# A change to a kernel

A Trainium2 kernel in raw Bass. Each change is traced through the code before it is run; then its result is given, and at the end why.

## The inputs

From the reference program:

~~~python
D_MODEL = 1024
BATCH = 1
SEQ = 256
DEPTH = 1
CONV_A_WIDTH = 512
CONV_A_K = 3
DN_HEADS = 8
DN_DK = 128
DN_DV = 128
DN_CONV_K = 5
CHUNK = 64
DN_QK = DN_HEADS * DN_DK
DN_VW = DN_HEADS * DN_DV
N_BRANCH = 2
D_FF = 2816
N_MOD = 9
EPS = 1e-6
SPLIT_SIZES = (
    CONV_A_WIDTH,
    CONV_A_WIDTH,
    CONV_A_WIDTH,
    2 * DN_QK + DN_VW,
    DN_VW,
    4 * DN_HEADS,
    N_BRANCH * D_MODEL,
)
IN_COLS = sum(SPLIT_SIZES)
SPLIT_OFFSETS = tuple(int(v) for v in np.cumsum(SPLIT_SIZES)[:-1])
DEPTH_2 = 2
N_MIXERS = 2
N_ATTN_LAYERS = (DEPTH_2 + 1) // 2
N_MLSTM_LAYERS = DEPTH_2 // 2
DA_HEADS = 8
DA_HEAD_DIM = 64
DA_V_DIM = 2 * DA_HEAD_DIM
DA_PROJ = 3 * DA_HEADS * 2 * DA_HEAD_DIM
Q_BLOCK = 128
REL_BUCKETS = 32
REL_MAX_DIST = 128
ML_HEADS = 4
ML_V_DIM = D_MODEL // ML_HEADS
ML_QK_DIM = ML_V_DIM // 2
ML_CHUNK = 64
CONV_WIDTH = 4
ML_QK_WIDTH = 2 * ML_HEADS * ML_QK_DIM
ML_V_WIDTH = ML_HEADS * ML_V_DIM
D_FF_2 = 4 * D_MODEL
_drawn_inputs = setup_inputs
def setup_inputs(seed=0):
    out = dict(first_inputs(seed))
    for name, value in second_inputs(seed + 1).items():
        if name != "x":
            out[name + "_2"] = value
    return out
def setup_inputs(seed=0):
    import zlib
    import numpy as np
    out = dict(_drawn_inputs(seed))
    spreads = {}
    factors = {'norm_ffn1': 4.169,
     'dn_norm': 8.0,
     'norm_ffn2': 7.014,
     'attn_lambda_q1_2': 8.0,
     'mlstm_norm_2': 2.844,
     'mlstm_b_i_2': 64.0,
     'mlstm_conv_b_2': 33.446,
     'mlstm_head_norm_2': 3.848}
    for name, (base, spread) in spreads.items():
        noise = np.random.default_rng([zlib.crc32(name.encode()), seed]).standard_normal(out[name].shape)
        drawn = base * np.exp(spread * noise) if base else spread * noise
        out[name] = __import__('jax').numpy.asarray(drawn.astype(out[name].dtype))
    for name, factor in factors.items():
        out[name] = (out[name] * factor).astype(out[name].dtype)
    return out
~~~

## The kernel

This version passes the check below. Parts that the changes do not touch are left out, as marked.

~~~python
from contextlib import ExitStack
import concourse.bass as bass
import numpy as np
from concourse import mybir
F32 = mybir.dt.float32
F32R = mybir.dt.float32r
ALU = mybir.AluOpType
ACT = mybir.ActivationFunctionType
AX = mybir.AxisListType
P = 128
S = 256
D = 1024
# ... lines 13 to 19 left out
CH = 64
HG = 4
# ... lines 22 to 40 left out
    same = (half[:, None] == half[None, :])
# ... lines 42 to 60 left out
    at, cols = {}, 0
    for k, v in parts.items():
        at[k] = (cols, v.shape[1])
# ... lines 64 to 78 left out
    after = np.where(k[None, :] >= q[:, None], 0.0, NEG)
# ... lines 80 to 83 left out
    at, cols = {}, 0
    for n, v in parts.items():
        at[n] = (cols, v.shape[1])
# ... lines 87 to 90 left out
        self.engine, self.sem, self.n = engine, sem, 0
# ... lines 92 to 97 left out
        self.engine, self.sem, self.n = engine, sem, {}
# ... lines 99 to 101 left out
class Plan:
    def __init__(self):
        self.slab, self.slabs, self.loads, self.sums, self.key = {}, [], [], {}, []
        self.uses, self.due = [0, 0, 0, 0], []
        self.shared, self.seen = {}, {0: 0, 1: 0, 10: 0}
    def weight(self, key, w, k0, nk, col, wide=False):
# ... lines 108 to 110 left out
        self.slabs.append((w, k0, nk, col, wide))
# ... lines 112 to 127 left out
        self.sums[key] = (b, self.uses[at] if at else self.uses[0] // 2)
# ... lines 129 to 140 left out
    def bank(self, *key):
        return self.sums[key]
def make_plan(A):
# ... lines 144 to 154 left out
    def columns(name, w, n, col=0):
# ... lines 156 to 218 left out
    for part in range(2):
        for j in range(2):
            plan.weight(("ao", part, j), A["attn_w_out_2"][0], 4 * part, 4, 2 * j * SLAB, True)
            plan.group("ao", part, j, 0)
            plan.group("ao", part, j, 1)
# ... lines 224 to 262 left out
def build(nc, A, out):
# ... lines 264 to 272 left out
    with ctx:
# ... lines 274 to 333 left out
        ktm = at("ktm", [P, 2, HG, P], F32, dl)
        vtm = at("vtm", [P, 2, HG, P], F32, dl + 4 * KB)
        decb = at("decb", [P, 4, HG, CH], F32, dl + 8 * KB)
        dec = at("dec", [P, 4, HG, CH], F32, dl + 12 * KB)
        st = at("st", [P, 2, HG, P], F32, dl + 8 * KB)
        bmat = at("bmat", [P, 4, HG, CH], F32, dl + 16 * KB)
        tmpc = at("tmpc", [P, 4, HG, CH], F32, dl + 20 * KB)
        oacc = at("oacc", [P, 2, HG, P], F32, dl + 20 * KB)
# ... lines 342 to 344 left out
        rr = at("rr", [P, HG, P], F32, dl + 24 * KB)
        vn = at("vn", [P, HG, P], F32, dl + 26 * KB)
# ... lines 347 to 349 left out
        vns = at("vns", [P, HG, P], F32, dl + 32 * KB)
        t3 = at("t3", [P, HG, P], F32, dl + 36 * KB)
        t1 = at("t1", [P, HG, P], F32, dl + 38 * KB)
        zs = [at("zs0", [P, HG, S], F32, dl + 40 * KB), at("zs1", [P, HG, S], F32, 92 * KB)]
        attm = at("attm", [P, 4, HG, CH], F32, 88 * KB)
# ... lines 355 to 390 left out
        nsq = at("nsq", [P, 2, S], F32, big + 55 * KB)
        ytm = [at(f"ytm{i}", [P, 2, S], F32, big + (57 + 2 * i) * KB) for i in range(2)]
        def row_at(p):
            return arow[4 if p == 13 else p % 2 + (2 if p in (14, 15) else 0)]
        def cs2(name):
            a, n = C2_at[name]
            return cst2[:, a - 384:a - 384 + n]
# ... lines 398 to 403 stand in the diff
        def s(name):
            if name not in SEM:
                SEM[name] = ctx.enter_context(nc.semaphore(name))
            return SEM[name]
        raw_loaded = [s(f"raw_loaded{r}") for r in range(SLOTS)]
        bank_free = {b: s(f"bank_free{b}") for b in (0, 1, 5, 6, 10, 13)}
# ... lines 410 to 415 left out
        TB, TX, TAB, TE, TG, TGN, TBN, TGS, TEG, TED, TES = range(11)
        TRK = TG
# ... lines 418 to 421 left out
        def pslice(ap, p):
            return ap[:, p * P:(p + 1) * P]
        def chunk(ap, c):
            o = (0, 2, 3, 1)[c] * CH
            return ap[:, o:o + CH]
        PAIR = [0, 1, 1, 0]
# ... lines 428 to 433 stand in the diff
            i = load_of[what]
            e.wait_ge(raw_loaded[i % SLOTS], 16 * (i // SLOTS) + 16)
            return i % SLOTS
        def raw_half(n, h):
            w, k0, nk, col, wide = plan.slabs[n]
            r = load_of[("weight", n)] % SLOTS
            if wide:
# ... lines 441 to 447 left out
        def low_ready(n, h):
            if h:
                return s("lo_ready1"), sum(raw_half(m, 1)[1] for m in range(n + 1))
            if by_pool(n):
                return s("lo_ready_pool"), by_gpsimd.index(n) + 1
            return s("lo_ready0"), by_vector.index(n) + 1
# ... lines 454 to 468 left out
        def _(sp):
            def load(i):
                kind, n = plan.loads[i]
                r = i % SLOTS
                if i >= SLOTS:
                    before, m = plan.loads[i - SLOTS]
                    if before == "ada":
                        p, a = divmod(m, 2)
                        if p in BY_VECTOR:
                            sp.wait_ge(s("row_sums"), 2 * BY_VECTOR.index(p) + a + 1)
                        else:
                            sp.wait_ge(s("ada_sums"), 2 * BY_TENSOR.index(p) + a + 1)
# ... lines 481 to 489 left out
                w, k0, nk, col, wide = plan.slabs[n]
                w = w.rearrange("(k p) n -> p k n", p=P)
                if wide:
# ... lines 493 to 496 left out
            for i in range(len(plan.loads)):
# ... lines 498 to 505 left out
                if 17 <= i < 21:
                    j, n = i - 17, ("a_log_fwd", "a_log_bwd", "dt_bias_fwd", "dt_bias_bwd")[i - 17]
                    sp.dma_start(abc[:, j, :], A[n].broadcast_to([P, HD])).then_inc(s("abc_in"), 16)
                if 21 <= i < 25:
                    j, n = i - 21, ("q1", "q2", "k1", "k2")[i - 21]
                    sp.dma_start(lamv[:, j, :], A[f"attn_lambda_{n}_2"].broadcast_to([P, 64])).then_inc(s("small_in"), 16)
# ... lines 512 to 519 left out
            for t in range(2):
                sp.wait_ge(s(f"y_ready{t}"), 2)
                cols = slice(t * 512, t * 512 + 512)
# ... lines 523 to 527 left out
        def _(pool):
            pool.memset(cpad, 0.0).then_inc(s("cpad_zero"), 1)
            for n in range(LAST + 1):
# ... lines 531 to 537 left out
                if plan.key[n][0] == "aqkv" and 4 <= AQKV.index(plan.key[n][1]) < 8:
                    if AQKV.index(plan.key[n][1]) == 4:
                        pool.wait_ge(s("first_rstd"), 1)
                    c = AQKV.index(plan.key[n][1]) - 4
# ... lines 542 to 548 left out
        def _(pe):
# ... lines 550 to 564 left out
            def mod_sums(p):
                if p in BY_VECTOR:
                    pe.wait_ge(s("row_sums"), 2 * BY_VECTOR.index(p) + 2)
# ... lines 568 to 575 left out
            def half(n, h, b, hl, first, last, ready=None, between={}):
                w, k0, nk, col, wide = plan.slabs[n]
                i = (2 * n + h) % HALVES
                sem, count = low_ready(n, h)
                ks = range(0, 4) if wide else kparts(nk)[h]
# ... lines 581 to 611 left out
            def u_ready(norm):
                return s("u_ready"), 8 * SPLIT.index(norm), 1
# ... lines 614 to 623 left out
            def squares(norm, tiles=(0, 1, 6, 7)):
                v = NORMS.index(norm)
# ... lines 626 to 744 left out
            def mixer():
# ... lines 746 to 768 left out
                follow.next("d_dp")
                columns("wb", 4, U, (s("yb_ready"), 0, 4))
                columns("wo", 4, (lambda k: mg_hl[:, k]), (s("mg_ready"), 0, 2), then="ffn2", pair=16)
            def gates():
                pe.wait_ge(s("wba_in"), 16)
                pe.wait_ge(s("uf_full"), 1)
                for p in range(2):
                    for side, rows in enumerate(SIDES):
# ... lines 777 to 794 left out
            def delta(hh, fill):
                H = [hh * HG + h for h in range(HG)]
                idn = cs("ident")
                if hh:
                    follow.next("d_dp")
                pe.wait_ge(s("silu_done"), 4 + 6 * hh)
                for p in range(2):
                    for h in range(HG):
                        for side in range(2):
# ... lines 804 to 806 left out
                            pe.matmul(bank(6)[SIDES[side], o:o + CH], kc, kc, start=True, stop=True)
                            mm = pe.matmul(bank(7)[SIDES[side], o:o + CH], kc, chunk(qkv[:, H[h], :], c),
# ... lines 809 to 817 left out
                follow.next("d_ap")
# ... lines 819 to 827 left out
                def over(rows, n):
                    return rows if n < 2 else SIDES[1 - SIDES.index(rows)]
                def pieces(b, left, right, into, out_of):
                    for q in range(2):
                        for h in range(HG):
                            for rows in SIDES:
                                for j in range(2):
# ... lines 835 to 839 left out
                                    if q == 1 and h == HG - 1 and rows == SIDES[1]:
# ... lines 841 to 843 left out
                follow.next("d_dp")
                for _ in range(2):
                    follow.next("d_ap")
                pieces(4, pcs, unit, stay, stay)
                fill("a5")
                follow.next("d_ap")
                pe.wait_ge(s("silu_done"), 6 + 6 * hh)
                turned(2, 2 * HD)
                follow.next("d_dp")
                for j in range(2):
                    follow.next("d_ap")
                for level in range(5):
                    if level:
                        for j in range(2):
                            follow.next("d_dp")
                    pieces(4, bmat, unit, over, stay)
                    if not level:
                        follow.next("d_dp")
                    pieces(6, amat, lambda rows, n, h: bmat[rows, n, h, :], over, stay)
                    fill(f"p{level}")
                    for j in range(2):
                        follow.next("d_ap")
                        follow.next("d_dp")
                    pieces(2, tmat, lambda rows, n, h: pcs[rows, n, h, :], stay, over)
                    fill(f"l{level}")
                for j in range(2):
                    follow.next("d_dp")
                for n in range(4):
                    p = PAIR[n]
                    fill(f"s{n}a")
                    if n:
                        for b, base in ((2, HD), (3, 0)):
                            follow.next("d_dp")
                            for h in range(HG):
                                for d in range(2):
                                    side = side_of(n, d)
                                    c = 3 - p if side else p
                                    mm = pe.matmul(bank(b)[SIDES[side], h * P:(h + 1) * P],
                                                   chunk(qkv[:, base + H[h], :], c), st[:, d, h, :],
                                                   start=True, stop=True)
# ... lines 884 to 908 stand in the diff
                    spread(1)
                fill("e")
                for p in range(2):
                    follow.next("d_dp")
                    for h in range(HG):
                        mm = pe.transpose(bank(2 + p)[:, h * P:(h + 1) * P], oacc[:, p, h, :], idn)
                    mm.then_inc(s("d_pd"), 1)
            def attention():
# ... lines 917 to 919 left out
                def scores(h):
# ... lines 921 to 923 left out
                    for blk, (o, n) in enumerate(((256, 128), (0, 256))):
                        for m in range(2):
                            r = slice(64 * m, 64 * m + 64)
# ... lines 927 to 959 left out
                def out_turned(part):
                    pe.wait_ge(s("a_on"), part + 1)
                    for h in range(4):
                        for t in range(2):
                            mm = pe.transpose(bank(OUT_BANKS[part][h // 2])[:, (h % 2) * S + t * P:(h % 2) * S + (t + 1) * P],
                                              otm[:, t, 4 * part + h, :], cs("ident"))
# ... lines 966 to 1023 left out
                for part in range(2):
                    for c in range(4):
                        b = open_bank("ao", part, c // 2, c % 2)
                        half(plan.slab[("ao", part, c // 2)], c % 2, b, lambda k: a_hl[k // 4][:, k % 4], True, True,
                             (s("a_ready"), 0, 2))
                        if part == 0:
# ... lines 1030 to 1155 left out
        def _(act):
            chain = Chain(act, s("act_order"))
            link = chain.link
            def split_hi(n, h):
# ... lines 1160 to 1167 left out
                act.copy(w_hi[t % HALVES][:, 0:k, :], src).then_inc(hi_ready, 1)
# ... lines 1169 to 1173 left out
            def low_out(key):
                b, before = plan.bank(*key)
                filled(key)
                for m in range(2):
                    op = act.copy(lowp[b != 10][:, m, :], two(b - 10 + m)[:, 1, :])
                op.then_inc(s(f"low_out{b}"), 1)
            def row_out(p):
                b, before = plan.bank("ada", p)
                act.wait_ge(s("ada_sums"), 2 * BY_TENSOR.index(p) + 2)
                if turn(p) >= 2:
                    act.wait_ge(s("mod_sums"), turn(p) - 1)
                act.copy(row_at(p), bank(b)).then_inc(bank_free[b], 1)
            def table(f):
                act.activation(act_mark, cc[:, 1:2], f)
            def norm(name):
                v = NORMS.index(name)
# ... lines 1190 to 1200 left out
            def shifted(name):
                first = 8 * SPLIT.index(name)
# ... lines 1203 to 1213 left out
            def fresh(name, key, c):
# ... lines 1215 to 1222 left out
                sl = slice(2 * c, 2 * c + 2)
# ... lines 1224 to 1229 left out
            def ffn(name, norm_name, then):
# ... lines 1231 to 1236 left out
                def mid(i):
                    act.wait_ge(s("mid_f"), MID[name] + i + 1)
                    act.copy(mid_hi[:, 2 * i:2 * i + 2, :], mt).then_inc(s("mid_hi_ready"), 1)
# ... lines 1240 to 1262 left out
            def evict(key, dst, f=None):
                b, _ = plan.bank(*key)
                filled(key)
                op = act.copy(dst, two(b)) if f is None else act.activation(dst, two(b), f)
# ... lines 1267 to 1301 left out
            link(act.copy(brow, bank(6)[0:8, 0:384]))
# ... lines 1303 to 1313 left out
            def take(kind, key, after):
                if kind == "qkv":
# ... lines 1316 to 1322 left out
                    act.copy(pad[n % 2][:, :, 2:2 + S], two(b))
# ... lines 1324 to 1329 left out
                elif kind == "b":
                    b, before = plan.bank(kind, key)
                    act.wait_ge(bank_free[b], before + 1)
                    sl = slice(2 * key, 2 * key + 2)
                    act.copy(ya_hl[:, sl, 0, :], yaf[:, sl, :]).then_inc(s("ya_hi_ready"), 1)
# ... lines 1335 to 1368 left out
            def mixer():
# ... lines 1370 to 1373 left out
                for i in range(HEADSTART):
                    next(pieces)
                    if i == 0:
                        act.wait_ge(s("u_ready"), 8 * SPLIT.index("mix") + 8)
# ... lines 1378 to 1382 left out
                    if i == 9:
                        act.wait_ge(s("brow_out"), 16)
                        act.dma_start(bias_dram, bias_row.broadcast_to([P, 8 * 384])).then_inc(s("bias_copies"), 16)
                    if i == 2:
                        row_out(13)
                    if i == 3:
                        act.wait_ge(s("ba_ps"), 1)
                        act.activation(tk(TB).rearrange("p (a b) -> p a b", a=2),
# ... lines 1391 to 1399 left out
                    if i == 7:
                        act.wait_ge(s("g_ps"), 1)
                        act.copy(tk(TGS), bank(4)[:, 0:32]).then_inc(s("gs_ready"), 1)
# ... lines 1403 to 1406 left out
                        act.activation(tk(TED), tk(TED), ACT.Exp).then_inc(s("eg_ready"), 1)
# ... lines 1408 to 1418 left out
                for j in range(4):
                    ahead(plan.slab[("wb", j)])
                    act.wait_ge(s("mg_f"), j + 1)
                    act.copy(mg_hi[:, 2 * j:2 * j + 2, :], yao[j // 2][:, 2 * (j % 2):2 * (j % 2) + 2, :])\
# ... lines 1423 to 1430 left out
            def heads_hi(c):
                act.copy(u_hi[:, 4 * c:4 * c + 4, :], qkv[:, 4 * c:4 * c + 4, :]).then_inc(s("yb_hi_ready"), 1)
            def delta(hh, fill):
                def b4(i):
                    return bank(i).rearrange("p (h c) -> p h c", h=HG)
                flat = lambda x: x.rearrange("q n h c -> q (n h c)")
                act.wait_ge(s("silu_done"), 4 + 6 * hh)
# ... lines 1438 to 1444 stand in the diff
                act.wait_ge(s("ssk_ready"), hh + 1)
                act.activation(tk(TE)[:, 0:8], tk(TX)[:, 16:24], ACT.Sqrt).then_inc(s("d_ad"), 1)
                fill("a1b")
                fill("a2")
                for j in range(2):
                    follow.next("d_pa")
                    act.copy(flat(amat[:, 2 * j:2 * j + 2]), bank(4 + j)).then_inc(s("d_ap"), 1)
                fill("a5")
                for p in range(2):
                    follow.next("d_pa")
                    op = act.copy(vtm[:, p, :, :], b4(2 + p))
                op.then_inc(s("d_ad"), 1)
                for level in range(5):
                    for j in range(2):
                        follow.next("d_pa")
                        act.copy(flat(tmat[:, 2 * j:2 * j + 2]), bank(4 + j)).then_inc(s("d_ap"), 1)
                    fill(f"p{level}")
                    fill(f"l{level}")
                for n in range(4):
                    fill(f"s{n}a")
                    if n:
                        follow.next("d_pa")
                        for h in range(HG):
                            e = tk(TEG).rearrange("q (n h) -> q n h", n=4)[:, n, hh * HG + h:hh * HG + h + 1]
                            op = act.activation(t3[:, h, :], bank(3)[:, h * P:(h + 1) * P], ACT.Copy, scale=e)
# ... lines 1470 to 1476 stand in the diff
                    heads_hi(0)
                fill("e0")
                follow.next("d_da")
                act.activation(tk(TE, 8), tk(TX, 8), ACT.Sqrt, bias=cc[:, 0:1], scale=1.0 / P).then_inc(s("d_ad"), 1)
                fill("e")
                if hh == 0:
# ... lines 1483 to 1489 left out
            def mlp(name, norm_name, then):
                first = MID[name]
                def mid(j):
                    act.wait_ge(s("mid_f"), first + j + 1)
                    act.copy(mid_hi[:, 2 * j:2 * j + 2, :], (mt, mt2)[j % 2]).then_inc(s("mid_hi_ready"), 1)
# ... lines 1495 to 1507 left out
            def attention():
# ... lines 1509 to 1518 left out
                def values(g):
                    act.wait_ge(s("a_vT"), g + 1)
                    act.copy(vt2[:, :, 2 * g:2 * g + 2, :], bank(4).rearrange("p (t h c) -> p t h c", t=2, h=2))\
                        .then_inc(s("a_v"), 1)
                def turned(h):
# ... lines 1524 to 1526 left out
                    act.copy(aT[h % 4], bank(6)[:, 0:384]).then_inc(s("a_aT"), 1)
# ... lines 1528 to 1537 left out
                def roots(part):
                    act.wait_ge(s("a_o"), 4 * part + 4)
                    r = stat[:, 16:32].rearrange("p (t h) -> p t h", t=2)[:, :, 4 * part:4 * part + 4]
                    act.activation(r, r, ACT.Sqrt, bias=cc[:, 0:1], scale=1.0 / P).then_inc(s("a_rms"), 1)
                def high(part):
                    for b in range(2):
                        act.wait_ge(s("a_oT"), 2 * part + b + 1)
                        act.activation(a_hl[part][:, 2 * b:2 * b + 2, 0, :], two(OUT_BANKS[part][b]), ACT.Copy, scale=lam[:, 6:7])\
                            .then_inc(s("a_uhi"), 1)
                act.wait_ge(s("bias_copies"), 16)
                for part, o, n in ((tz[:, :, 0:S], P - 1, S), (tz[:, :, S:S + P], 2 * P - 1, P)):
                    act.dma_start(part, bass.AP(tensor=bias_dram.tensor, offset=o,
# ... lines 1550 to 1553 left out
                act.wait_ge(s("ss_ready"), NORMS.index("attn") + 1)
# ... lines 1555 to 1610 left out
            def mlstm():
# ... lines 1612 to 1619 left out
                def values(h):
                    act.wait_ge(s("m_vT"), h + 1)
                    act.copy(vt3[:, :, 2 * h:2 * h + 2, :], bank(7).rearrange("p (t m c) -> p t m c", t=2, m=2))\
# ... lines 1623 to 1646 left out
                def high(h):
                    act.wait_ge(s("m_uf"), h + 1)
                    act.copy(m_hl[0][:, 2 * h:2 * h + 2, :], uf[:, 2 * h:2 * h + 2, :]).then_inc(s("m_uhi"), 1)
# ... lines 1650 to 1663 left out
                act.copy(acol, bank(3)[:, 384:400].rearrange("p (t h) -> p t h", t=2)).then_inc(s("m_acol_in"), 1)
# ... lines 1665 to 1713 left out
        def _(dve):
            chain = Chain(dve, s("dve_order"))
            link = chain.link
            mul, add, sub = ALU.mult, ALU.add, ALU.subtract
# ... lines 1718 to 1731 left out
            def mod_out(p):
                b, before = plan.bank("mod", p)
                dve.wait_ge(s("mod_sums"), turn(p) + 1)
                dve.tensor_tensor(modc[:, 4 * p:4 * p + 4], bank(b)[:, 0:4], prm[:, B_ADA + 4 * p:B_ADA + 4 * p + 4], add)\
                    .then_inc(bank_free[b], 1)
                dve.wait_ge(bank_free[b], before + 1)
            def rows(p, a):
                done = 2 * BY_VECTOR.index(p) + a
# ... lines 1740 to 1745 left out
                for k in range(4):
                    x, c = raw4[r][:, k, :], cpad[:, 4 * a + k, 0:1]
                    op = (dve.scalar_tensor_tensor(row, x, c, row, mul, add) if a or k else
# ... lines 1749 to 1754 left out
            def square(c):
                sl = slice(2 * c, 2 * c + 2)
                dve.tensor_tensor(uf[:, sl, :], hT[:, sl, :], hT[:, sl, :], mul).then_inc(s("sq_ready"), 1)
            def summed(name, c):
                if c == 0 or c == 3 and name not in LATE[:-1]:
                    return
                dve.wait_ge(s("sq_ready"), 4 * NORMS.index(name) + c + 1)
                op = dve.tensor_tensor(uf[:, 0:2, :], uf[:, 0:2, :], uf[:, 2 * c:2 * c + 2, :], add)
# ... lines 1763 to 1775 left out
            def root(name):
                dve.wait_ge(s("rms_ready"), [n for n in NORMS if not n.startswith("mlp")].index(name) + 1)
                link(dve.reciprocal(rstd, rms))
            def low(name, c):
                dve.wait_ge(s("u_hi_ready"), 8 * SPLIT.index(name) + 2 * c + 2)
# ... lines 1781 to 1786 left out
            def shifted_low(name, k):
                dve.wait_ge(s("u_hi_ready"), 8 * SPLIT.index(name) + k + 1)
                dve.scalar_tensor_tensor(u_lo[:, k, :], uf[:, k, :], mod_at(MODS[name])[:, k:k + 1],
                                         u_hi[:, k, :].bitcast(F32), add, sub).then_inc(s("u_ready"), 1)
# ... lines 1791 to 1836 left out
            def ffn(name, norm_name, gate, then):
# ... lines 1838 to 1845 left out
                def mid_low(i):
                    dve.wait_ge(s("mid_hi_ready"), MID[name] + i + 1)
                    sl = slice(2 * i, 2 * i + 2)
# ... lines 1849 to 1909 left out
            def take(kind, key, low):
# ... lines 1911 to 1923 left out
                elif kind == "v":
# ... lines 1925 to 1927 left out
                    sl = slice(2 * key, 2 * key + 2)
# ... lines 1929 to 1943 left out
            def conv(n, m):
                k = 8 * (n % 6 // 2) + HG * (n // 6) + 2 * (n % 2) + m
                y = cacc[n % 2][:, m, :]
                for t in (0, 1, 3, 4):
                    w = prm[:, CONV_DN + 24 * t + k:CONV_DN + 24 * t + k + 1]
                    x = pad[n % 2][:, m, t:t + S]
                    op = dve.scalar_tensor_tensor(y, x, w, y, mul, add)
# ... lines 1951 to 1954 left out
            def conv_a(t):
                for m in range(4):
                    w = prm[:, CONV_A + 4 * t + m:CONV_A + 4 * t + m + 1]
                    x = cv[:, m, t:t + S]
                    op = (dve.tensor_scalar(yaf[:, m, :], x, w, None, mul) if t == 0 else
                          dve.scalar_tensor_tensor(yaf[:, m, :], x, w, yaf[:, m, :], mul, add))
                link(op)
            def ya_low(j):
                sl = slice(2 * j, 2 * j + 2)
# ... lines 1964 to 2003 left out
            def mixer():
# ... lines 2005 to 2013 left out
                dve.tensor_reduce(lam[:, 0:2], lamv[:, 0:2, :], AX.X, add).then_inc(s("a_lam"), 1)
                pieces = fill_pieces(FIRST + FILL)
                for i in range(HEADSTART):
# ... lines 2017 to 2019 left out
                    if i == 4:
# ... lines 2021 to 2023 left out
                        link(dve.tensor_scalar(lam[:, 4:5], lam[:, 4:5], -LAMBDA_INIT, None, add))
                        link(dve.tensor_scalar(lam[:, 6:7], prm[:, SUBLN:SUBLN + 1], 1.0 - LAMBDA_INIT, None, mul))
                    if i == 7:
                        dve.wait_ge(s("gs_ready"), 1)
                        dve.wait_ge(s("eg_ready"), 1)
                        dve.tensor_tensor(tk(TED), bank(4)[:, 32:64], tk(TGS), sub).then_inc(s("dg_ready"), 1)
# ... lines 2030 to 2043 left out
                for j in range(4):
# ... lines 2045 to 2047 left out
                    sl = slice(2 * (j % 2), 2 * (j % 2) + 2)
# ... lines 2049 to 2051 left out
                    dve.tensor_tensor(x, x, mt, add).then_inc(s("mg_f"), 1)
# ... lines 2053 to 2061 left out
            def gates():
# ... lines 2063 to 2065 left out
                link(dve.tensor_tensor(v2(TX), bank(3)[:, 0:64].rearrange("p (a b) -> p a b", a=2)[:, :, 16:32],
                                       abc[:, None, 2:4, :].rearrange("p o a b -> p o (a b)").broadcast_to([P, 2, 16]), add))
                dve.scalar_tensor_tensor(tk(TAB), tk(TX), -1.0, tk(TX), mul, ALU.max).then_inc(s("sp_abs"), 1)
                dve.wait_ge(s("sp_ln"), 1)
                link(dve.scalar_tensor_tensor(tk(TX), tk(TX), 0.0, tk(TAB), ALU.max, add))
                link(dve.scalar_tensor_tensor(v2(TG), v2(TX), -1.0, tok[:, TE:TE + 1, 0:16].broadcast_to([P, 2, 16]),
                                              mul, mul))
                for src, dst in ((TG, TGN), (TB, TBN)):
                    for side, rows in enumerate(SIDES):
# ... lines 2075 to 2082 left out
            def wide(x, w):
                return x[:, :, None].broadcast_to([P, HG, w])
            def over(x, m):
                return x[:, None, :].broadcast_to([P, m, CH])
            def decay_rows(hh):
                dve.wait_ge(s("g_ready"), 1)
                for n in range(4):
                    op = dve.tensor_tensor(dec[:, n], wide(of(TGN, hh)[:, n], CH), over(cs("c01" if n < 2 else "c23"), HG), mul)
                op.then_inc(s("g_dp"), 1)
            def decay_logits(hh):
                dve.wait_ge(s("g_pd"), hh + 1)
                for n in range(4):
                    src = bank(2 + n // 2)[:, (n % 2) * S:(n % 2 + 1) * S].rearrange("q (h c) -> q h c", h=HG)
                    op = dve.tensor_tensor(dec[:, n], src, wide(of(TGS, hh)[:, n], CH), sub)
                link(op)
                for n in range(4):
                    op = dve.tensor_tensor(dec[:, n], dec[:, n], over(cs("neg01" if n < 2 else "neg23"), HG), add)
                op.then_inc(s("g_da"), 1)
            def heads_low(c):
                dve.wait_ge(s("yb_hi_ready"), c + 1)
                sl = slice(4 * c, 4 * c + 4)
                dve.tensor_tensor(u_lo[:, sl, :], qkv[:, sl, :], u_hi[:, sl, :].bitcast(F32), sub)\
                    .then_inc(s("yb_ready"), 1)
            def delta(hh, fill):
                hs = slice(hh * HG, hh * HG + HG)
                t4 = lambda r: of(r, hh)
# ... lines 2109 to 2113 left out
                link(dve.tensor_reduce(ssk, own, AX.X, add))
                dve.tensor_scalar(ssk, ssk, EPS, None, add).then_inc(s("ssk_ready"), 1)
# ... lines 2116 to 2118 left out
                dve.tensor_tensor(t4(TRK)[:, 0:2], t4(TBN)[:, 0:2], r2, mul)
                dve.tensor_tensor(t4(TRK)[:, 2], t4(TBN)[:, 2], r2[:, 1], mul)
                link(dve.tensor_tensor(t4(TRK)[:, 3], t4(TBN)[:, 3], r2[:, 0], mul))
                dve.wait_ge(s("g_ad"), hh + 1)
                for n in range(4):
                    op = dve.tensor_tensor(decb[:, n], dec[:, n], wide(t4(TRK)[:, n], CH), mul)
                link(op)
                def by_pair(b, n):
                    return bank(b).rearrange("q (p h c) -> q p h c", p=2, h=HG)[:, PAIR[n]]
                for n in range(4):
                    op = dve.tensor_tensor(pcs[:, n], by_pair(6, n), decb[:, n], mul)
                link(op)
                dve.memset(cc[:, 3:4], 0.0).then_inc(s("d_dp"), 1)
                lv = cs("levels").rearrange("q (l c) -> q l c", l=6)
                link(dve.tensor_tensor(flat(tmpc), flat(pcs), over(lv[:, 0], 4 * HG), mul))
                dve.tensor_tensor(flat(bmat), over(cs("identc"), 4 * HG), flat(tmpc), sub).then_inc(s("d_dp"), 1)
# ... lines 2135 to 2143 stand in the diff
                rs = tk(TE, 16)
                nk = rs[:, 0:8].rearrange("q (p h) -> q p h", p=2)
                link(dve.reciprocal(rs[:, 8:16], rs[:, 8:16]))
                link(dve.tensor_scalar(rs[:, 8:16], rs[:, 8:16], float(P) ** -0.5, None, mul))
                link(dve.tensor_tensor(tk(TX)[:, 8:16], rs[:, 8:16], rs[:, 8:16], mul))
                fill("a5")
                for level in range(5):
                    mask = lv[:, level + 1:level + 2, :].broadcast_to([P, 2 * HG, CH])
                    for j in range(2):
                        follow.next("d_pd")
                        dve.tensor_tensor(flat(pcs[:, 2 * j:2 * j + 2]), bank(6 + j).rearrange("q (m c) -> q m c", c=CH),
                                          mask, mul).then_inc(s("d_dp"), 1)
                    fill(f"p{level}")
                    for j in range(2):
                        follow.next("d_pd")
                        x = flat(bmat[:, 2 * j:2 * j + 2])
                        dve.tensor_tensor(x, x, bank(2 + j).rearrange("q (m c) -> q m c", c=CH), sub)\
                            .then_inc(s("d_dp"), 1)
                    if level == 4:
                        follow.next("d_ad")
                        dve.tensor_tensor(rr, vtm[:, PAIR[0]], wide(nk[:, PAIR[0]], P), mul).then_inc(s("d_dp"), 1)
                    fill(f"l{level}")
                def squared(p):
                    link(dve.tensor_tensor(osq[:, p], oacc[:, p], oacc[:, p], mul))
                    link(dve.tensor_reduce(tk(TX, 8)[:, HG * p:HG * p + HG], osq[:, p], AX.X, add))
                for n in range(4):
                    p = PAIR[n]
                    fill(f"s{n}a")
                    if n:
                        link(dve.tensor_tensor(t1, vtm[:, p], wide(nk[:, p], P), mul))
                        follow.next("d_pd")
                        for h in range(HG):
                            op = dve.scalar_tensor_tensor(rr[:, h, :], bank(2)[:, h * P:(h + 1) * P],
                                                          t4(TAB)[:, n, h:h + 1], t1[:, h, :], mul, add)
                        op.then_inc(s("d_dp"), 1)
                    fill(f"s{n}b")
# ... lines 2180 to 2187 stand in the diff
                            for d in range(2):
                                es = tok[:, TES + side_of(n, d), :].rearrange("q (n h) -> q n h", n=4)[:, n, hs]
                                op = dve.tensor_tensor(st[:, d], st[:, d], wide(es, P), mul)
                            link(op)
                        follow.next("d_pd")
                        for d in range(2):
                            bd = bank(6 + d).rearrange("q (h c) -> q h c", h=HG)
                            op = (dve.tensor_tensor(st[:, d], st[:, d], bd, add) if n else dve.tensor_copy(st[:, d], bd))
                        op.then_inc(s("d_dp"), 1)
                    if n:
                        follow.next("d_ad")
# ... lines 2199 to 2206 stand in the diff
                        link(op)
                squared(0)
                dve.tensor_tensor(tk(TX, 8), tk(TX, 8), tk(TX)[:, 8:16], mul).then_inc(s("d_da"), 1)
                if hh:
                    heads_low(0)
                else:
# ... lines 2213 to 2220 left out
                for p in range(2):
                    dve.tensor_tensor(oacc[:, p], oacc[:, p], wide(tk(TE, 8)[:, HG * p:HG * p + HG], P), mul)\
                        .then_inc(s("d_dp"), 1)
# ... lines 2224 to 2233 left out
                op.then_inc(s("d_dp"), 1)
                if hh == 1:
                    dve.memset(cc[:, 3:4], 0.0).then_inc(s("d_da"), 1)
            def mlp(name, norm_name, then):
                def mid_low(j):
                    dve.wait_ge(s("mid_hi_ready"), MID[name] + j + 1)
                    sl = slice(2 * j, 2 * j + 2)
                    dve.tensor_tensor(mid_lo[:, sl, :], (mt, mt2)[j % 2], mid_hi[:, sl, :].bitcast(F32), sub)\
                        .then_inc(s("mid_ready"), 1)
                for j in range(16):
# ... lines 2244 to 2251 left out
                    if j == 1:
                        dve.wait_ge(s("ss_ready"), NORMS.index(norm_name) + 1)
                        link(dve.tensor_scalar(rms, bank(2)[:, 0:S], 1.0 / D, EPS, mul, add))
# ... lines 2255 to 2276 left out
            def evict(key, dst, r):
                b, _ = plan.bank(*key)
                filled(key)
                return dve.tensor_tensor(dst, two(b), r[:, None, :].broadcast_to([P, 2, S]), mul).then_inc(bank_free[b], 1)
            def attention():
# ... lines 2282 to 2285 left out
                dve.scalar_tensor_tensor(mt[:, 0, :], rms, EPS * D, bank(2)[:, S:2 * S], mul, add).then_inc(s("second_ss"), 1)
# ... lines 2287 to 2290 left out
                def scores(h):
# ... lines 2292 to 2295 left out
                    for m in range(2):
                        op = dve.scalar_tensor_tensor(x[:, m, :], bank(2 + m)[:, 0:384], 64 ** -0.5, tz[:, h, :], mul, add)
# ... lines 2298 to 2302 left out
                def combine(h):
# ... lines 2304 to 2311 left out
                    for blk, (o, n) in enumerate(((256, 128), (0, 256))):
                        op = dve.scalar_tensor_tensor(a[:, o:o + n], x[:, 1, o:o + n], r[:, 2 + blk:3 + blk], x[:, 0, o:o + n], mul, add)
                    op.then_inc(s("a_comb"), 1)
                def normed(part):
                    dve.wait_ge(s("a_rms"), part + 1)
                    r = stat[:, 16:32].rearrange("p (t h) -> p t h", t=2)[:, :, 4 * part:4 * part + 4]
                    link(dve.reciprocal(r, r))
                    for t in range(2):
                        x = otm[:, t, 4 * part:4 * part + 4, :]
                        op = dve.tensor_tensor(x, x, r[:, t, :, None].broadcast_to([P, 4, P]), mul)
                    op.then_inc(s("a_on"), 1)
                def lows(part):
                    for b in range(2):
                        dve.wait_ge(s("a_uhi"), 2 * part + b + 1)
                        x = a_hl[part][:, 2 * b:2 * b + 2]
                        dve.scalar_tensor_tensor(x[:, :, 1, :], two(OUT_BANKS[part][b]), lam[:, 6:7], x[:, :, 0, :].bitcast(F32), mul, sub)\
# ... lines 2328 to 2363 left out
                dve.tensor_tensor(wg2g, wg2, g2[:, :, None].broadcast_to([P, KD, 2 * ML_H]), mul)\
                    .then_inc(s("wg_ready"), 1)
                combine(6)
                def added(part, c, then):
                    dve.wait_ge(halves_done, 2 * plan.slab[("ao", part, c // 2)] + c % 2 + 1)
                    residual(("ao", part, c // 2, c % 2), c, then)
# ... lines 2370 to 2387 left out
            def mlstm():
                IG, X, T, LF, AR, CM, NCM, EM, ONE = range(9)
                row = lambda k: rows2[0:4, k, :]
                def take(i):
                    kind, j = MSLABS[i]
                    if kind == "mqk":
                        evict((kind, j), pad2[MSILU.index(j) % 2][:, :, 3:3 + S], rstd)
                    else:
                        evict((kind, j), vo[:, 2 * j:2 * j + 2, :], rstd)
                def conv2(e):
# ... lines 2398 to 2401 left out
                    for t in range(4):
                        for m in range(2):
                            c = CONV2 + 8 * t + 2 * MSILU[e] + m
                            w, x, y = prm[:, c:c + 1], pad2[e % 2][:, m, t:t + S], cac2[e % 2][:, m, :]
                            op = (dve.tensor_scalar(y, x, w, None, mul) if t == 0 else
                                  dve.scalar_tensor_tensor(y, x, w, y, mul, add))
# ... lines 2408 to 2410 left out
                def logits():
# ... lines 2412 to 2414 left out
                    dve.tensor_scalar(row(IG), row(IG), bif[:, 0:1], None, add)
                    link(dve.tensor_scalar(row(X), row(X), bif[:, 1:2], None, add))
                    dve.memset(row(ONE), 1.0)
                    dve.scalar_tensor_tensor(row(T), row(X), -1.0, row(X), mul, ALU.max).then_inc(s("m_x"), 1)
                def scans():
                    dve.wait_ge(s("m_ln"), 1)
                    link(dve.scalar_tensor_tensor(row(LF), row(X), 0.0, row(T), ALU.min, sub))
                    link(dve.tensor_tensor_scan(row(X), row(ONE), row(LF), 0.0, mul, add))
# ... lines 2423 to 2425 left out
                    dve.tensor_tensor(row(EM), row(X), row(CM), add).then_inc(s("m_m"), 1)
                def spread(h):
                    rowp, x = bank(2)[:, (h % 2) * S:(h % 2 + 1) * S], ex2[h % 2]
                    dve.wait_ge(s("m_row"), h // 2 + 1)
                    dve.tensor_tensor(x[:, 0:S], rowp, cs2("after"), add)
                    dve.tensor_tensor(x[:, S:S + P], rowp[:, P:S], cs2("after")[:, 0:P], add).then_inc(s("m_d"), 1)
# ... lines 2432 to 2438 left out
                def squared(g):
                    dve.wait_ge(s("m_em"), 1)
                    dve.wait_ge(s("m_ss"), 2 * g + 2)
                    sl = slice(4 * g, 4 * g + 4)
# ... lines 2443 to 2451 left out
                    dve.scalar_tensor_tensor(root2[:, sl], ss2[:, sl], 1.0 / 256, dsq2[:, sl], mul, add).then_inc(s("m_r2"), 1)
                def normed(g):
# ... lines 2454 to 2456 left out
                    for h in (2 * g, 2 * g + 1):
                        if h >= 2:
                            dve.wait_ge(s("m_T"), h - 1)
                        dve.tensor_tensor(ytm[h % 2], two(5 + h % 2),
                                          root2[:, 2 * h:2 * h + 2, None].broadcast_to([P, 2, S]), mul).then_inc(s("m_y"), 1)
# ... lines 2462 to 2469 left out
                def lows(h):
                    dve.wait_ge(s("m_uhi"), h + 1)
                    sl = slice(2 * h, 2 * h + 2)
# ... lines 2473 to 2564 left out
~~~

## The check

Each version is built for the chip and then run in the instruction-level simulator with its race detector on. The run must end, and the outputs must be finite and agree with the reference within bounds. A version can fail by a data race, a semaphore race, a deadlock, NaN or inf, wrong values, a read of memory that it has not written, or a refusal by the build. The simulator fills memory that was never written with NaN and refuses most reads of bytes that still belong to an earlier tile. The race detector takes semaphore waits and drains, with what follows from them, as order. Queue order serves between TensorE's matmuls and transposes, except in the row-tile case below; on another engine it does not order a compute instruction's write after an earlier compute instruction's read, whatever the distance. It also counts as data races, when nothing orders them, two engines on one PSUM bank and 32-partition quadrant, reads included; two matmuls from different row tiles of one tiling mode into one bank and quadrant; and two Pool instructions in which different Q7 cores both read or both write the same 16 partitions, the cores being counted from each operand's start partition. A wait on an engine's compute instruction covers its earlier compute instructions. Most reads of SBUF or PSUM bytes last written under another tensor's name are refused, padding included.

## Change 1, to the kernel above

~~~diff
--- before.py
+++ after.py
@@ -398,6 +398,8 @@
         ps = [ctx.enter_context(nc.psum_tensor(f"ps{i}", [P, 512], F32)) for i in range(8)]
         def bank(i):
             return ps[i][:, :]
+        def two_heads(b, part):
+            return bank(b)[:, part * S:(part + 1) * S].rearrange("q (h c) -> q h c", h=2)
         def two(b):
             return bank(b).rearrange("p (k t) -> p k t", k=2)
         SEM = {}
@@ -428,6 +430,9 @@
         SIDES = (slice(0, CH), slice(CH, P))
         def side_of(n, d):
             return d if n < 2 else 1 - d
+        def crossed(h, rows):
+            return SIDES[1 - SIDES.index(rows)] if h >= HG // 2 else rows
+        QUARTERS = [(h, rows) for g in range(HG // 2) for rows in SIDES for h in (g, g + HG // 2)]
         def kparts(nk):
             return (range(0, min(4, nk)), range(4, nk))
         def arrived(e, what):
@@ -884,25 +889,24 @@
                             mm.then_inc(s("d_pd" if b == 2 else "d_pa"), 1)
                     fill(f"s{n}b")
                     follow.next("d_dp")
-                    for h in range(HG):
-                        for rows in SIDES:
-                            mm = pe.matmul(bank(4)[rows, h * P:(h + 1) * P], bmat[rows, n, h, :], rr[rows, h, :],
-                                           start=True, stop=True)
+                    for h, rows in QUARTERS:
+                        mm = pe.matmul(bank(4 + h // 2)[crossed(h, rows), h % 2 * P:(h % 2 + 1) * P], bmat[rows, n, h, :], rr[rows, h, :],
+                                       start=True, stop=True)
                     mm.then_inc(s("d_pd"), 1)
                     fill(f"s{n}c")
                     follow.next("d_dp")
                     if n < 3:
                         for h in range(HG):
                             for d in range(2):
-                                rows = SIDES[side_of(n, d)]
+                                rows = crossed(h, SIDES[side_of(n, d)])
                                 mm = pe.matmul(bank(6 + d)[:, h * P:(h + 1) * P], ktm[rows, p, h, :], vns[rows, h, :],
                                                start=True, stop=True)
                         mm.then_inc(s("d_pd"), 1)
                     follow.next("d_ap")
-                    for h in range(HG):
-                        for rows in SIDES:
-                            mm = pe.matmul(bank(5)[rows, h * P:(h + 1) * P], attm[rows, n, h, :], vn[rows, h, :],
-                                           start=True, stop=True)
+                    for h, rows in QUARTERS:
+                        x = crossed(h, rows)
+                        mm = pe.matmul(bank(4 + h // 2)[rows, (2 + h % 2) * P:(3 + h % 2) * P], attm[x, n, h, :], vn[x, h, :],
+                                       start=True, stop=True)
                     mm.then_inc(s("d_pd"), 1)
                 fill("e0")
                 if hh == 0:
@@ -1438,7 +1442,10 @@
                 act.activation(sqq, qkv[:, hh * HG:hh * HG + HG, :], ACT.Square).then_inc(s("d_ap"), 1)
                 for p in range(2):
                     follow.next("d_pa")
-                    act.copy(ktm[:, p, :, :], b4(4 + p)).then_inc(s("d_ap"), 1)
+                    act.copy(ktm[:, p, 0:2, :], b4(4 + p)[:, 0:2, :])
+                    for rows in SIDES:
+                        op = act.copy(ktm[crossed(2, rows), p, 2:4, :], b4(4 + p)[rows, 2:4, :])
+                    op.then_inc(s("d_ap"), 1)
                 fill("a1")
                 follow.next("d_pa")
                 act.activation(tk(TE)[:, 8:16], bank(2)[:, 8:16], ACT.Sqrt, bias=cc[:, 0:1]).then_inc(s("d_ap"), 1)
@@ -1470,7 +1477,9 @@
                         op.then_inc(s("d_ad"), 1)
                     fill(f"s{n}b")
                     follow.next("d_dp", (25 + 3 * hh, 4, 4, 4)[n])
-                    act.copy(vn, b4(4)).then_inc(s("d_ap"), 1)
+                    for g in range(2):
+                        op = act.copy(vn[:, 2 * g:2 * g + 2], two_heads(4 + g, 0))
+                    op.then_inc(s("d_ap"), 1)
                     fill(f"s{n}c")
                 if hh:
                     filled(("ga", 3))
@@ -2135,9 +2144,13 @@
                 fill("a1")
                 fill("a1b")
                 for n in range(4):
-                    op = dve.tensor_tensor(attm[:, n], by_pair(7, n), decb[:, n], mul)
+                    dve.tensor_tensor(attm[:, n, 0:2], by_pair(7, n)[:, 0:2], decb[:, n, 0:2], mul)
+                    for rows in SIDES:
+                        op = dve.tensor_tensor(attm[crossed(2, rows), n, 2:4], by_pair(7, n)[rows, 2:4], decb[rows, n, 2:4], mul)
                 op.then_inc(s("d_dp"), 1)
-                dve.tensor_tensor(t4(TED), t4(TED), t4(TRK), mul)
+                dve.tensor_tensor(t4(TB)[:, :, 0:2], t4(TED)[:, :, 0:2], t4(TRK)[:, :, 0:2], mul)
+                for rows in SIDES:
+                    dve.tensor_tensor(t4(TB)[crossed(2, rows), :, 2:4], t4(TED)[rows, :, 2:4], t4(TRK)[rows, :, 2:4], mul)
                 link(dve.tensor_scalar(t4(TAB), t4(TEG), -1.0, None, mul))
                 fill("a2")
                 follow.next("d_ad")
@@ -2180,8 +2193,11 @@
                     if n == 3:
                         squared(1)
                     follow.next("d_pd")
-                    b4 = bank(4).rearrange("q (h c) -> q h c", h=HG)
-                    dve.tensor_tensor(vns, b4, wide(t4(TED)[:, n], P), mul).then_inc(s("d_dp"), 1)
+                    for g in range(2):
+                        hs2 = slice(2 * g, 2 * g + 2)
+                        op = dve.tensor_tensor(vns[:, hs2], two_heads(4 + g, 0),
+                                               t4(TB)[:, n, hs2, None].broadcast_to([P, 2, P]), mul)
+                    op.then_inc(s("d_dp"), 1)
                     fill(f"s{n}c")
                     if n < 3:
                         if n:
@@ -2199,8 +2215,10 @@
                         if n >= 2:
                             link(dve.tensor_tensor(t3, t3, oacc[:, p], add))
                     follow.next("d_pd")
-                    b5 = bank(5).rearrange("q (h c) -> q h c", h=HG)
-                    op = dve.tensor_tensor(oacc[:, p], t3, b5, add) if n else dve.tensor_copy(oacc[:, p], b5)
+                    for g in range(2):
+                        hs2 = slice(2 * g, 2 * g + 2)
+                        y, x = oacc[:, p, hs2], two_heads(4 + g, 1)
+                        op = dve.tensor_tensor(y, t3[:, hs2], x, add) if n else dve.tensor_copy(y, x)
                     if n < 3:
                         op.then_inc(s("d_dp"), 1)
                     else:
~~~

### Trace

1. The diff, hunk by hunk.
- `two_heads(b, part)`: columns `part*256:(part+1)*256` of a bank, viewed as [128, 2, 128].
- `crossed(h, rows)` swaps the 64-partition halves for h = 2, 3. With A = 0:64 and B = 64:128, `QUARTERS` = (0,A), (2,A), (0,B), (2,B), (1,A), (3,A), (1,B), (3,B).
- TensorE scan: the `bmat`·`rr` matmuls write columns 0:256 of banks 4 and 5; the `ktm`·`vns` matmuls take crossed rows; the `attm`·`vn` matmuls write columns 256:512 of banks 4 and 5.
- ScalarE `ktm` copy: one becomes three per p, `d_ap` on the last.
- ScalarE `vn` copy: two copies, banks 4 and 5.
- VectorE `attm`: three ops per n; the `TED*TRK` product goes to `TB`.
- VectorE `vns`: two ops, banks 4 and 5, scaled by `TB`.
- VectorE `oacc`: two ops, columns 256:512 of banks 4 and 5.

2. Semaphore counts. Each old `then_inc` has one replacement on the last instruction of its group, so the counts of `d_pd`, `d_ap` and `d_dp`, and the constant `(25 + 3 * hh, 4, 4, 4)`, keep their meaning. A wait on the last op covers the earlier ops of that engine. No wait is removed.

3. Layout, run for h = 0 and h = 2.
- First group: (0,A) writes bank 4 [A, 0:128]; (2,A) writes bank 5 [B, 0:128] from `bmat[A, n, 2]`, `rr[A, 2]`. (3,B) writes bank 5 [A, 128:256]. All eight blocks are covered once.
- `vn[:, 2:4]` and `vns[:, 2:4]` copy bank 5 partition for partition and so hold crossed halves. `t4(TB)[crossed, :, 2:4]` is crossed too, so the scale matches.
- `ktm[crossed(2, rows), p, 2:4]` holds natural side `rows`; the state matmul reads `ktm` and `vns` at `crossed(h, ...)`, the same natural side.
- Third group: (2,A) reads `attm[B, n, 2]`, `vn[B, 2]`, both natural side A, and writes bank 5 [A, 256:384]. `two_heads(5, 1)` gives `oacc[:, p, 2:4]` uncrossed. The values agree throughout.

4. Row tiles on one bank and quadrant. The Trainium skill, "TensorE: Matmul & The Clock Gate", states that the row tile comes from the start partition of the SBUF operands and the column tile from the output's start partition. The Trainium skill, "PSUM — Partial Sum Buffer", warns that queue order does not keep two row tiles apart on one bank and quadrant.
- Before, in the scan's first and third groups: bank 4 [A] and bank 5 [A] were written only from row tile A, [B] only from B.
- After, first group: bank 4 [A] from tile A, bank 4 [B] from B, bank 5 [B] from A, bank 5 [A] from B. No clash inside the group.
- Third group: bank 4 as before; bank 5 [A] from B-rows (`x = crossed`), bank 5 [B] from A-rows. The same assignment as the first group, so trips n = 0 to 3 agree with each other.
- State matmuls: output `bank(6 + d)[:, ...]` spans all four quadrants. Before, `rows = SIDES[side_of(n, d)]` did not depend on h, so bank 6 saw one row tile per trip and bank 7 the other.

5. Do the state matmuls now mix row tiles in one bank? For hh = 0, n = 0, `side_of(0, d) = d`:
- h=0: d=0 rows A into bank 6 [:, 0:128]; d=1 rows B into bank 7.
- h=1: d=0 rows A into bank 6 [:, 128:256]; d=1 rows B into bank 7 [:, 128:256].
- h=2: d=0 rows B into bank 6 [:, 256:384]; d=1 rows A into bank 7 [:, 256:384].
- h=3: as h=2, columns 384:512.

All eight have K = 64 and M = 128, hence one tiling mode. Bank 6 receives tile A (h=0,1) and tile B (h=2,3) on all quadrants, and bank 7 the reverse. The loop contains no wait: `follow.next("d_dp")` stands before it, and `mm.then_inc(s("d_pd"), 1)` follows the last. That `d_dp` comes from the VectorE `vns` op, which waited on the first group, so it orders nothing among these eight. The adjacent pair h=1,d=1 and h=2,d=0 is followed at once by h=2,d=1 into bank 7 from the other tile. Disjoint columns do not help, as the rule goes by bank and quadrant. For n = 1 the pattern repeats; for n = 2, `side_of = 1 - d` mirrors it; n = 3 skips the loop. This is a race by the check's definition on every schedule.

6. Banks 4 and 5 between engines, n = 0.
- VectorE reads both after `d_pd`; ScalarE reads them after `follow.next("d_dp", ...)`. The body of `follow.next` is left out; with step 4 and four `d_dp` increments per trip (`rr`, `vns`, `st`, `oacc`) the count fits the `vns` increment.
- The third group now writes bank 4, after `follow.next("d_ap")`, which covers both ScalarE copies and through them the `vns` reads.
- The first group at n+1 writes bank 5 while `oacc` of trip n read it. It waits on the `d_dp` of `rr` at n+1, a later VectorE op, which covers those reads. Ordered.
- At n = 0 the first group waits on the level-4 `rr` increment, after VectorE's last reads; ScalarE's `tmat` copies from banks 4 and 5 were awaited through `d_ap` before `pieces(2, ...)`.

7. `TB` as new destination. `t4(TB)` covers n = 0..3 for this hh's heads, written by three ops. The earlier reader is `gates`, which forms `TBN` from `TB`; later VectorE work passes `link` waits and `g_ad` before this write. The loop body at lines 2075 to 2082 is left out, so other readers cannot be listed. The following `link(...)` on the `TAB` op covers the three writes before `vns` reads them. For hh = 1 the head columns differ. `TED` is no longer overwritten, and the only printed later reader moved to `TB`.

8. Operand legality. The crossed `attm` op has one PSUM input and one SBUF input, both starting at `rows`, with the output on the other half, 64 partitions from 0 or 64. The crossed `TB` op has both SBUF inputs at `rows`, so the same-quadrant rule for two SBUF inputs holds. The `vns` and `oacc` ops have one PSUM input each, in fp32. Whether a 64-partition ScalarE or VectorE op may write the other half the Trainium skill does not say outright; no printed line shows a refusal. Matmuls with rows A and output B already occur in `pieces` through `over`, and their tile position follows the operand starts 0 and 64, both allowed positions.

9. New neighbours on one engine. The three `ktm` copies, three `attm` ops and three `TB` ops write disjoint partition and head ranges and do not read each other's output. No SBUF or PSUM is added.

10. Weighing. Counts, layout and cross-engine order close in steps 2, 3, 6 and 7. A build refusal of the half-crossing writes of step 8 would come earlier but is only possible and rests on no printed line. The mixing of row tiles in banks 6 and 7 in step 5 is certain, first at hh = 0, n = 0, h = 2. The forecast is a data race reported as a PSUM bank conflict between those matmuls.

Verdict before the run: it fails with a data race (chance of passing: 8 in 100).

### Result

The version failed with a data race.

~~~text
PsumBankConflict: PSUM bank conflict (core 0): PE WRITE(ps6) and the earlier PE WRITE(ps6) both use PSUM bank 6, partitions 0-31, and nothing orders them: the earlier instruction is PE instruction #2556 and engine PE is only synchronized with PE instructions through #2529. PSUM collision: two Tensor Engine matmuls from different row tiles (stationary operands at SBUF partitions 0 and 64, tiling mode 64x128) write the same PSUM bank quadrant (partitions 0-127 and 0-127) without ordering. The PE array runs different row tiles of one tiling mode concurrently; on trn2 this is NRT error 1004 (PSUM_COLLISION) at 4 or more fp32 columns per matmul and silently wrong sums at 1-2 columns.
Prior Instruction I-4922 :  PE Matmult out=[dt.float32@ps6_set+128:[[512, 128], [1, 128]]] in=[dt.float32@vns_126_set+128:[[512, 64], [1, 128]], dt.float32@ktm_110_set+128:[[1024, 64], [1, 128]]] start_tensor_calc=True stop_tensor_calc=True tile_size=(64, 128) tile_position=(0, 0) 
Current Instruction I-4924 :  PE Matmult out=[dt.float32@ps6_set+256:[[512, 128], [1, 128]]] in=[dt.float32@vns_126_set+33024:[[512, 64], [1, 128]], dt.float32@ktm_110_set+65792:[[1024, 64], [1, 128]]] start_tensor_calc=True stop_tensor_calc=True tile_size=(64, 128) tile_position=(64, 0) 
~~~

## Trying a fix

Step 5 of the trace found this fault. The earlier write, at `ps6_set+128` from partition 0, is h=1, d=0. The current one, at `ps6_set+256` from partition 64, is h=2, d=0, where `crossed` swaps rows. A repair must give each row tile its own bank within a trip.

~~~diff
--- before.py
+++ after.py
@@ -900,5 +900,5 @@
                             for d in range(2):
                                 rows = crossed(h, SIDES[side_of(n, d)])
-                                mm = pe.matmul(bank(6 + d)[:, h * P:(h + 1) * P], ktm[rows, p, h, :], vns[rows, h, :],
+                                mm = pe.matmul(bank(6 + (d ^ h // 2))[:, h * P:(h + 1) * P], ktm[rows, p, h, :], vns[rows, h, :],
                                                start=True, stop=True)
                         mm.then_inc(s("d_pd"), 1)
@@ -2208,6 +2208,8 @@
                         follow.next("d_pd")
                         for d in range(2):
-                            bd = bank(6 + d).rearrange("q (h c) -> q h c", h=HG)
-                            op = (dve.tensor_tensor(st[:, d], st[:, d], bd, add) if n else dve.tensor_copy(st[:, d], bd))
+                            for g in range(2):
+                                hs2 = slice(2 * g, 2 * g + 2)
+                                y, x = st[:, d, hs2], two_heads(6 + (d ^ g), g)
+                                op = dve.tensor_tensor(y, y, x, add) if n else dve.tensor_copy(y, x)
                         op.then_inc(s("d_dp"), 1)
                     if n:
~~~

For n = 0 and 1 bank 6 receives only tile A and bank 7 only tile B; n = 2 swaps them after the `st` reads were awaited. The reader fetches each head pair from the same bank and columns, and its last op keeps the one `d_dp` increment. The new risk is a mismatch of direction and bank. A second fault behind the first, perhaps another reader of `TB` in left-out lines, weighs more. Chance of passing: 86 in 100.

The patched version passed the check.

The pass, with no run on a chip, confirms that the patch cures the fault: in each trip bank 6 and bank 7 each take one row tile, and `st` reads the moved blocks. It adds no wait and gives up no part of the change; the `st` update takes four ops instead of two. "A repair must give each row tile its own bank" is too strict: a semaphore between the tiles would also order them. The feared fault at `TB` did not show.

## Why change 1 failed

The deciding rule is that different row tiles of one tiling mode may not write one bank and quadrant unordered. The Trainium skill, "PSUM — Partial Sum Buffer", states it and reports the collision error at four or more fp32 columns, so these 128-column matmuls can raise it on a chip too. Before the change `rows` ignored h, so each bank saw one row tile per trip.

The trace in hindsight. The forecast was right, and step 5 decided it by running the state loop at n = 0.

The doubt of step 8 is settled for the build: half-crossing ScalarE and VectorE writes were accepted, and the patched version keeps them; their behaviour on a chip is not run. The mirrored mixing in bank 7, which the message does not name, is also removed in the patched version. Steps 2 and 6 rested on the left-out body of `follow.next`, step 7 on the left-out loop body in `gates`; the pass shows no fault from either.

To carry over. When a change moves the start partition of the SBUF operands of matmuls with K below 128, per head or per trip, list for each PSUM bank and quadrant which row tiles write it between two waits. Two row tiles of one tiling mode that write one bank and quadrant need separate banks, separate quadrants, or a semaphore wait or an explicit drain that orders them, even on disjoint columns.
